# A change to a kernel

A Trainium2 kernel in Tile for eight cores. Each change is traced through the code before it is run; then its result is given, and at the end why.

## The inputs

From the reference program:

~~~python
D_MODEL = 1024
BATCH = 1
SEQ = 256
DEPTH = 2
CTX_LEN = 256
GRID_W = 64
HEAD_DIM = 64
ROPE_BASE = 10000.0
Q_BLOCK = 128
EPS = 1e-6
N_MOD = 9
N_BRANCH = 4
BRANCH_W = D_MODEL // 2
A_Q_HEADS = BRANCH_W // HEAD_DIM
A_KV_HEADS = 2
A_GROUP = A_Q_HEADS // A_KV_HEADS
B_CH = BRANCH_W
CONV_W = 31
C_HEADS = BRANCH_W // (2 * HEAD_DIM)
C_V_DIM = 2 * HEAD_DIM
D_GROUPS = 4
D_GROUP_CH = BRANCH_W // D_GROUPS
D_FF = 256 * ((8 * D_MODEL // 3 + 255) // 256)
ATTN_SCALE = HEAD_DIM ** -0.5
IN_SIZES = (A_Q_HEADS * HEAD_DIM, A_KV_HEADS * HEAD_DIM, A_KV_HEADS * HEAD_DIM,
            2 * B_CH,
            C_HEADS * 2 * HEAD_DIM, C_HEADS * 2 * HEAD_DIM, C_HEADS * C_V_DIM,
            D_GROUPS * D_GROUP_CH,
            N_BRANCH * D_MODEL)
IN_COLS = sum(IN_SIZES)
kernel_name = 'hybrid_prefix_dit_block'
_drawn_inputs = setup_float32
def setup_float32(seed: int = 0) -> dict:
    key = jax.random.key(0)
    ks = jax.random.split(key, 21)
    def nrm(k, shape, scale):
        return jax.random.normal(k, shape, jnp.float32) * scale
    return {
        'x': nrm(ks[0], (BATCH, SEQ, D_MODEL), 1.0),
        'c': nrm(ks[1], (BATCH, D_MODEL), 1.0),
        'ctx': nrm(ks[2], (BATCH, CTX_LEN, D_MODEL), 1.0),
        'c_ctx': nrm(ks[3], (D_MODEL,), 1.0),
        'ada_w': nrm(ks[4], (DEPTH, D_MODEL, N_MOD * D_MODEL), 0.5 * D_MODEL ** -0.5),
        'ada_b': nrm(ks[5], (DEPTH, N_MOD * D_MODEL), 0.01),
        'norm_g': 1.0 + nrm(ks[6], (DEPTH, 3, D_MODEL), 0.02),
        'ffn_w1': nrm(ks[7], (DEPTH, 2, D_MODEL, D_FF), D_MODEL ** -0.5),
        'ffn_w3': nrm(ks[8], (DEPTH, 2, D_MODEL, D_FF), D_MODEL ** -0.5),
        'ffn_w2': nrm(ks[9], (DEPTH, 2, D_FF, D_MODEL), D_FF ** -0.5),
        'w_in': nrm(ks[10], (DEPTH, D_MODEL, IN_COLS), D_MODEL ** -0.5),
        'qk_norm_a': 1.0 + nrm(ks[11], (DEPTH, 2, HEAD_DIM), 0.02),
        'conv_w': nrm(ks[12], (DEPTH, CONV_W, B_CH), CONV_W ** -0.5),
        'conv_b': nrm(ks[13], (DEPTH, B_CH), 0.01),
        'conv_ln_g': 1.0 + nrm(ks[14], (DEPTH, B_CH), 0.02),
        'conv_ln_b': nrm(ks[15], (DEPTH, B_CH), 0.01),
        'diff_lam': nrm(ks[16], (DEPTH, 4, HEAD_DIM), 0.1),
        'diff_subln_g': 1.0 + nrm(ks[17], (DEPTH, C_V_DIM), 0.02),
        'w_branch': nrm(ks[18], (DEPTH, N_BRANCH, BRANCH_W, D_MODEL), BRANCH_W ** -0.5),
        'w_out': nrm(ks[19], (DEPTH, D_MODEL, D_MODEL), D_MODEL ** -0.5),
        'final_g': 1.0 + nrm(ks[20], (D_MODEL,), 0.02),
    }
def setup_float32(seed=0):
    import zlib
    import numpy as np
    out = dict(_drawn_inputs(seed))
    spreads = {}
    factors = {'ada_b': 3.831,
     'norm_g': 6.366,
     'qk_norm_a': 8.0,
     'conv_b': 30.493,
     'conv_ln_g': 31.728,
     'conv_ln_b': 60.013,
     'diff_lam': 3.535,
     'diff_subln_g': 27.154,
     'final_g': 8.793}
    for name, (base, spread) in spreads.items():
        noise = np.random.default_rng([zlib.crc32(name.encode()), seed]).standard_normal(out[name].shape)
        drawn = base * np.exp(spread * noise) if base else spread * noise
        out[name] = jnp.asarray(drawn.astype(out[name].dtype))
    for name, factor in factors.items():
        out[name] = (out[name] * factor).astype(out[name].dtype)
    return out
def setup_inputs():
    return {k: jnp.asarray(v).astype(jnp.bfloat16) for k, v in setup_float32(0).items()}
~~~

## The kernel

This version passes the check below. Parts that the changes do not touch are left out, as marked.

~~~python
import math
import ml_dtypes
import numpy as np
import concourse.bass as bass
from concourse import mybir
from concourse.kernels.custom_comms import mesh
AF = mybir.ActivationFunctionType
OP = mybir.AluOpType
AX = mybir.AxisListType
BF = mybir.dt.bfloat16
F16 = mybir.dt.float16
F32 = mybir.dt.float32
I32 = mybir.dt.int32
SYNC = mybir.DependencyInfo(mybir.DependencyClass.Sync, mybir.DependencyReason.DATA)
RG = [list(range(8))]
EIGHT = ("core_a", "core_b", "hbm")
EPS = 1e-6
class _Event:
    def __init__(self):
        self.done, self.t = False, 0.0
    def set(self, t):
        self.done, self.t = True, t
class _Thread:
    def __init__(self, gen, prio, t):
        self.gen, self.prio, self.t = gen, prio, t
        self.need, self.end = None, _Event()
class _Order:
# ... lines 28 to 30 left out
        self.threads, self.cur = [], None
        self.banks = [0.0] * self.BANKS
    def spawn(self, gen, prio=None):
        th = _Thread(gen, self.cur.prio if prio is None else prio, self.cur.t if self.cur else 0.0)
        self._step(th)
        if not th.end.done:
            self.threads.append(th)
        return th.end
    def _step(self, th):
        old, self.cur = self.cur, th
# ... lines 41 to 44 left out
        self.cur = old
    def cost(self, e, d, lat=0.08):
        th = self.cur
        st = max(th.t, self.free[e])
        self.free[e] = st + d
        th.t = st + d + (0.0 if e == "P" else lat)
    def fill(self, gap):
        n = int(min(gap, 4.0) / 0.27)
        for _ in range(n):
            self.keep_warm()
        self.free["P"] += 0.27 * n
    def run(self):
        while self.threads:
            best = None
            for th in self.threads:
                n = th.need
                if isinstance(n, _Event):
                    if not n.done:
                        continue
                    st = max(th.t, n.t)
                elif n == "bank":
                    if len(self.banks) <= (0 if th.prio < 3 else 2):
                        continue
                    st = max(th.t, min(self.banks))
                else:
                    st = max(th.t, self.free[n])
# ... lines 71 to 74 left out
            _, th, st = best
# ... lines 76 to 112 left out
def _tables():
# ... lines 114 to 133 left out
    C, S = np.cos(a) / np.sqrt(128), np.sin(a) / np.sqrt(128)
    dc = np.zeros((128, 2, 128))
    for half in range(2):
# ... lines 137 to 142 left out
def kernel(tc, ins, outs):
# ... lines 144 to 152 left out
    hi = np.float32(EPS).astype(ml_dtypes.bfloat16)
# ... lines 154 to 156 left out
    es = contextlib.ExitStack()
    with es:
        cst = es.enter_context(tc.sbuf_pool(name="cst", bufs=1))
        wff = es.enter_context(tc.sbuf_pool(name="wff", bufs=2))
        wad = es.enter_context(tc.sbuf_pool(name="wad", bufs=2))
        wmx = es.enter_context(tc.sbuf_pool(name="wmx", bufs=2))
# ... lines 163 to 165 left out
        order = _Order()
        spawn, cost = order.spawn, order.cost
        V = _Eng(order, "V", nc.vector, 0.07, 0.00104)
        A = _Eng(order, "A", nc.scalar, 0.14, 0.00064)
        warm = pswarm.tile([128, 512], F32, name="warm")
        def keep_warm():
            nc.tensor.matmul(warm[:], ident, c16[:].rearrange("p a f -> p (a f)"), start=True, stop=True)
        order.keep_warm = keep_warm
        def bank():
            return psp.tile([128, 512], F32, name="ps")
        def ps():
            yield "bank"
# ... lines 178 to 187 stand in the diff
            yield
        dma = nc.sync.dma_start
        chain = []
        def wdma(out, in_, depth=2):
            i = nc.sync.dma_start(out=out, in_=in_)
            if len(chain) >= depth:
                tc.add_manual_dep(i.ins, chain[-depth].ins.name, SYNC, reason="weight pacing")
            chain.append(i)
        def bc(v):
            return v.unsqueeze(2).broadcast_to([128, 8, 32])
# ... lines 198 to 205 stand in the diff
        ada = {}
        def load_ada(l, j):
            t = wad.tile([128, 3072], BF, name="ada")
            for a in range(3):
                o = j * 3072 + a * 1024
# ... lines 211 to 219 stand in the diff
        dma(out=pA[0:72], in_=ins["ada_b"][0].rearrange("(r f) -> r f", f=128))
        dma(out=pA[72:120], in_=ins["norm_g"].rearrange("a b (r f) -> (a b r) f", f=128))
        dma(out=pA[120:128], in_=ins["final_g"].rearrange("(r f) -> r f", f=128))
        eps2 = cst.tile([2, 2, 256], BF, name="eps2")
        dma(out=eps2[:], in_=ep_d[:])
# ... lines 225 to 229 left out
        def load_ffn(l, i):
            w13 = wff.tile([128, 8, 2, 352], BF, name="w13")
            w2 = wff.tile([128, 3, 1024], BF, name="w2")
# ... lines 233 to 243 left out
        def sm(**kw):
            small.append(lambda: dma(**kw))
        sm(out=pB[0:72], in_=ins["ada_b"][1].rearrange("(r f) -> r f", f=128))
        sm(out=pB[72:74], in_=ins["qk_norm_a"].rearrange("a b f -> a (b f)"))
        sm(out=pB[74:76], in_=ins["diff_subln_g"][:, :])
        for i, nm in enumerate(("conv_b", "conv_ln_g", "conv_ln_b")):
            sm(out=pB[76 + 2 * i:78 + 2 * i, 0:64], in_=ins[nm][:, :])
        for l in range(2):
            cw = ins["conv_w"][l]
# ... lines 253 to 259 stand in the diff
        sm(out=cs[:], in_=cs_d[:])
        csh = cst.tile([128, 2, 128], F32, name="csh")
        sm(out=csh[:], in_=cs_d[:, :, bass.ds((pid % 2) * 128, 128)])
        dct = cst.tile([128, 128], F16, name="dct")
        sm(out=dct[:], in_=dc_d[:, bass.ds(pid % 2, 1), :].rearrange("p a f -> p (a f)"))
        dtt = cst.tile([128, 2, 2, 256], F16, name="dtt")
        sm(out=dtt[:], in_=dt_d[:])
        cb = cst.tile([1, 2, 64], BF, name="cb")
        sm(out=cb[:], in_=ins["conv_b"].rearrange("(o l) f -> o l f", o=1))
        mixw = {}
        def load_mix(l):
# ... lines 271 to 273 left out
            def part(start, n):
                nonlocal o
                wdma(out=w[:, :, o:o + n], in_=s[:, :, bass.ds(start, n)])
# ... lines 277 to 282 left out
            part((pid // 2) * 128 + 2816, 128)
            part(pid * 64, 64)
            part((pid // 4) * 64 + 512, 64)
# ... lines 286 to 305 stand in the diff
        PAR, MOD, NT, KV, DG, LAM, SG, hgb, yps, EV = {}, {}, {}, {}, {}, {}, {}, {}, {}, {}
        H = {s: cst.tile([128, 256], F32, name=f"h{s}") for s in (0, 1)}
        sil = cst.tile([128, 2], F32, name="silc")
        sc4 = cst.tile([128, 2, 2], F16, name="sc4")
        parT = cst.tile([128, 128], F32, name="parT")
        par2 = cst.tile([128, 128], F32, name="par2")
        GQ = cst.tile([128, 2], F32, name="gq")
        for s in (0, 1):
            yps[s] = cst.tile([128, 288], F16, name=f"yp{s}")
            nc.gpsimd.memset(yps[s][:], 0.0)
        def setup_a():
            yield from A.activation(sil[:], ccol[:], AF.Tanh, scale=0.5)
            yield from V.scalar_tensor_tensor(sil[:], sil[:], 1.0, ccol[:], OP.add, OP.mult)
            yield from V.tensor_scalar(sil[:], sil[:], 0.5, None, OP.mult)
            yield from V.tensor_copy(sc4[:, :, 0], sil[:])
            yield from V.tensor_tensor(sc4[:, :, 1], sil[:], sc4[:, :, 0], OP.subtract)
        def setup_x():
            p = yield from ps()
# ... lines 324 to 333 stand in the diff
            rel()
        def setup_b():
            p = yield from ps()
            yield "P"
            mm(p[:, 0:128], pB[:], ident, start=True, stop=True)
# ... lines 339 to 347 stand in the diff
            yield from V.tensor_reduce(sm_[:], pr[:], AX.X, OP.add)
            ex = act.tile([128, 2], F32, name="lex")
            yield from A.activation(ex[:], sm_[:], AF.Exp)
            lam = cst.tile([128, 1], F32, name=f"lam{l}")
# ... lines 352 to 357 stand in the diff
            hg = cst.tile([64, 2], F32, name=f"hg{l}")
# ... lines 359 to 366 stand in the diff
                    dg[:, j:j + 4], idt[:].unsqueeze(1).broadcast_to([128, 4, 64]), 0.5,
                    par2[:, 82 + 16 * l + j:86 + 16 * l + j].unsqueeze(2).broadcast_to([128, 4, 64]), OP.mult, OP.mult)
            DG[l] = dg
        def mods(l, j):
            t = ada[l, j]
            p = yield from ps()
# ... lines 373 to 377 left out
            yield from V.tensor_reduce(mine[:], p[:, 0:96].rearrange("p (f b) -> p f b", b=2), AX.X, OP.add)
            rel()
            ev = act.tile([128, 8, 48], F32, name="mev", bufs=1)
            mesh.tile_mesh_allgather_device(tc, ev[:], mine[:], "R p f -> S p R f", replica_groups=RG, stream="m")
            yield from wait(3.2 if (l, j) == (0, 0) else 5.5)
            red = act.tile([128, 3, 8, 2], F32, name="mred")
            yield from V.tensor_reduce(red[:].rearrange("p a b c -> p (a b c)"), ev[:].rearrange("p r f -> p f r"), AX.X, OP.add)
# ... lines 385 to 391 stand in the diff
            MOD[l, j] = m
        def rsqrt(v, P, N, tag, bufs):
            y = act.tile([P, N], F32, name="rqa", tag=tag, bufs=bufs)
            yield from V.tensor_scalar(y[:].bitcast(I32), v.bitcast(I32), -0.5, 1597463007.0, OP.mult, OP.add)
            a = act.tile([P, N], F32, name="rqt", tag=tag, bufs=bufs)
            yield from V.tensor_tensor(a[:], y[:], y[:], OP.mult)
            yield from V.tensor_tensor(a[:], a[:], v, OP.mult)
            q = act.tile([P, N], F32, name="rqb", tag=tag, bufs=bufs)
            yield from V.scalar_tensor_tensor(q[:], a[:], -10.0 / 3, a[:], OP.add, OP.mult)
# ... lines 401 to 407 stand in the diff
            for k in range(8):
                mm(p[:, 0:32], ones, sq[:, k * 32:(k + 1) * 32], start=(k == 0), stop=False)
            mm(p[:, 0:32], eps2[:, 0, 0:128], eps2[:, 1, 0:32], start=False, stop=True)
            r = yield from rsqrt(p[:, 0:32], 128, 32, "rq32", 8)
            rel()
            return r
        def norm_ag(s, l, j):
# ... lines 415 to 426 stand in the diff
            mesh.tile_mesh_allgather_device(tc, nt[:], n16[:], "R p f -> S p R f", replica_groups=RG, stream=f"s{s}")
            NT[s] = nt[:].rearrange("p r (c t) -> p r c t", t=32)
            yield from wait(3.4)
# ... lines 430 to 448 stand in the diff
                yield from A.activation(o, i, AF.Copy, scale=g)
            else:
                yield from V.tensor_scalar(o, i, g, None, OP.mult)
        def evac2(send, p, d, s, l, j):
# ... lines 453 to 458 stand in the diff
            yield EV["mod", l, 2 * i]
            w13, w2 = ffw[l, i]
            nt = NT[s]
            hh = act.tile([128, 3, 256], F16, name=f"hh{s}", bufs=1)
            def post(m, p):
                M = MS[m]
                st = act.tile([128, 256], F32, name="fsil", tag="t1k", bufs=10)
                yield from A.activation(st[0:M], p[0:M, 0:256], AF.Tanh, scale=0.5)
                yield from V.scalar_tensor_tensor(st[0:M], st[0:M], 1.0, p[0:M, 0:256], OP.add, OP.mult)
                yield from V.tensor_tensor(hh[0:M, m, :], st[0:M], p[0:M, 256:512], OP.mult)
                rel()
            ends = []
            for m in range(3):
                M = MS[m]
                p = yield from ps()
                for g in range(2):
                    yield "P"
                    for k in range(8):
                        mm(p[0:M, g * 256:(g + 1) * 256], w13[:, k, g, m * 128:m * 128 + M], nt[:, :, k, :],
                           start=(k == 0), stop=(k == 7))
# ... lines 479 to 500 stand in the diff
            nt = NT[s]
            p = yield from ps()
# ... lines 503 to 506 left out
            yield from A.activation(th[:], p[64:128, 0:256], AF.Tanh, scale=0.5)
            yp = yps[s]
            yield from V.scalar_tensor_tensor(yp[0:64, 15:271], th[:], 1.0, p[0:64, 0:256], OP.add, OP.mult)
# ... lines 510 to 519 left out
            st = act.tile([128, 2, 2], F32, name="cst2", bufs=2)
# ... lines 521 to 525 left out
            ev = act.tile([128, 8, 4], F32, name="cev", bufs=2)
# ... lines 527 to 529 left out
            yield from wait(2.6)
# ... lines 531 to 541 left out
            xn = act.tile([128, 2, 64], F16, name="cxn")
            for t in range(2):
                yield from A.activation(xn[:, t, :], yc[:, t * 64:(t + 1) * 64], AF.Identity, scale=rs[:, t:t + 1], bias=nm[:, t:t + 1])
            p = yield from ps()
            yield "P"
            for t in range(2):
                mm(p[0:64, t * 128:(t + 1) * 128], xn[:, t, :], ident, start=True, stop=True)
            th2 = act.tile([64, 256], F32, name="cth2", tag="t1k", bufs=10)
            u = act.tile([64, 256], F32, name="cu", tag="t1k", bufs=10)
# ... lines 551 to 569 stand in the diff
            t1 = act.tile([128, n], F32, name="rt1" + tag, tag="t1k", bufs=10)
            t2 = act.tile([128, n], F32, name="rt2" + tag, tag="t1k", bufs=10)
            yield from V.tensor_tensor(t1[:], src, cst_[:, 0, :], OP.mult)
            yield from V.tensor_tensor(t2[:], p2[:, 0:n], cst_[:, 1, :], OP.mult)
            rel()
            return t1, t2
        def kv_tiles(l):
            if l not in KV:
                ka = act.tile([64, 512], F16, name="ka", bufs=1)
# ... lines 579 to 582 left out
        def values(s, l):
            w = mixw[l][0]
            nt = NT[s]
            _, _, v = kv_tiles(l)
            p = yield from ps()
            for t in range(2):
                yield "P"
                for k in range(8):
                    for q in range(4):
                        mm(p[q * 32:q * 32 + 32, t * 192:(t + 1) * 192], nt[:, t * 4 + q, k, :],
                           w[:, k, OVA:OVA + 192], quarter=True, start=(k == 0), stop=(k == 7), tile_position=(0, q * 32))
            yield from A.copy(v[:, 2 * s:2 * s + 2, :].rearrange("p a f -> p (a f)"), p[:, 0:384])
            rel()
        def gqa_qk(s, l, queries, box):
            w = mixw[l][0]
            nt = NT[s]
            ka, _, _ = kv_tiles(l)
            so = s * 256
            p = yield from ps()
# ... lines 602 to 608 stand in the diff
            mm(p2[:, 0:256], blk, sq[:], start=True, stop=False)
            mm(p2[:, 0:256], eps2[:, 0, 0:128], eps2[:, 1, :], start=False, stop=True)
            rs = yield from rsqrt(p2[:, 0:256], 128, 256, "t1k", 10)
            rel()
            yield EV["const", l]
            gq = GQ[:, l:l + 1]
            if queries:
                qa = act.tile([64, 256], F16, name=f"qa{s}", bufs=1)
                box["qa"] = qa
# ... lines 618 to 629 left out
        def diff_k(s, l):
# ... lines 631 to 633 left out
            _, kc, _ = kv_tiles(l)
# ... lines 635 to 648 left out
        def diff_q(s, l, box):
# ... lines 650 to 660 left out
            if s == 0:
                t1, t2 = yield from rope(src, 128, csh, lo, "q")
                rel()
                yield from V.tensor_tensor(t1[:], t1[:], t2[:], OP.add)
                src = t1[:]
            yield from split((qc[:, 0, :], qc[:, 1, :]), src, lo)
            if s == 1:
                rel()
        def fourier(s, l, Y):
            w = mixw[l][0]
            nt = NT[s]
            p = yield from ps()
# ... lines 673 to 686 stand in the diff
            yield "P"
            for half in range(2):
                n = 0
                for t in range(2):
                    for a in range(2):
# ... lines 692 to 698 stand in the diff
            nt = NT[s]
            for n in range(0, 4, 2):
                p = yield from ps()
# ... lines 702 to 706 left out
                yield from A.activation(gt[:, n:n + 2, :].rearrange("p a f -> p (a f)"), p[:], AF.Tanh, scale=0.5)
                rel()
        def softmax(p, nk):
# ... lines 710 to 716 stand in the diff
            return e, sm_
        def diag(sc, k=None):
            d = act.tile([128, 128], F16, name="sdg", bufs=6)
            yield from V.tensor_scalar(d[:], ident, sc, k, OP.mult, *([OP.mult] if k else []))
            return d
        def attend_c(s, l, box, Y):
            qc = box["qc"]
            _, kc, v = KV[l]
            k0 = 0 if s == 0 else 256
            nk = 512 - k0
# ... lines 727 to 729 left out
            def one(a):
# ... lines 731 to 738 left out
                if a == 1:
                    yield EV["const", l]
                    yield from V.tensor_tensor(sm_[:], sm_[:], LAM[l][:], OP.mult)
                got[a] = e, (yield from diag(sm_[:]))
            x0 = spawn(one(0))
            yield from one(1)
            yield x0
            p = yield from ps()
            yield "P"
            for t in range(nt_):
# ... lines 749 to 762 stand in the diff
            yield from A.copy(o16[:], p[:, 0:128])
            rel()
            yield from V.tensor_scalar(ms[:], ms[:], 1.0 / 128, EPS, OP.mult, OP.add)
            rs = yield from rsqrt(ms[:], 128, 1, "rq1", 8)
            d = yield from diag(rs[:], 0.375)
# ... lines 768 to 774 stand in the diff
            ka, _, v = KV[l]
            k0 = 0 if s == 0 else 256
            nk = 512 - k0
            nt_ = nk // 128
            p = yield from ps()
            yield "P"
            mm(p[:, 0:nk], qa[:, a * 128:a * 128 + 128], ka[:, k0:512], start=True, stop=True)
            e, sm_ = yield from softmax(p[:, 0:nk], nk)
            rel()
            d = yield from diag(sm_[:])
            p = yield from ps()
            yield "P"
# ... lines 787 to 793 stand in the diff
            yield "P"
# ... lines 795 to 857 stand in the diff
            b = 3.5 if s else 1.5
            lead = 1
            parts = [spawn(gqa_qk(s, l, q, box), lead), spawn(diff_k(s, l), lead)]
            if q:
                parts.append(spawn(diff_q(s, l, box), lead + 0.5 * s))
            parts.append(spawn(values(s, l), lead))
            if q:
# ... lines 865 to 870 stand in the diff
            if not q:
                return
# ... lines 873 to 882 stand in the diff
                EV["mod", l, j] = _Event()
# ... lines 884 to 890 stand in the diff
            h = H[0]
            ha = act.tile([128, 256], F32, name="nha", tag="t1k", bufs=10)
            r = spawn(rstd_of_ev(h, rs_ := []))
            yield from V.scalar_tensor_tensor(b3(ha[:]), b3(h[:]), 0.375, bc(parT[:, 120:128]), OP.mult, OP.mult)
            yield r
            n16 = act.tile([128, 256], F16, name="n16")
            yield from V.tensor_tensor(b3(n16[:]), b3(ha[:]), rs_[0][:].unsqueeze(1).broadcast_to([128, 8, 32]), OP.mult)
            p = yield from ps()
            yield "P"
            for c in range(8):
# ... lines 901 to 910 stand in the diff
                    out=out[0].rearrange("(r t) (q d) -> q t r d", t=32, q=4)[q], in_=oe[q * 32:q * 32 + 32])
        def stream(s):
            yield EV["x"]
            for l in range(2):
                yield from norm_ag(s, l, 0)
                yield from ffn(s, l, 0)
# ... lines 917 to 921 left out
                yield from ffn(s, l, 1)
            yield from final()
        def mod_thread():
            def go(l, j):
                yield from mods(l, j)
                EV["mod", l, j].set(order.cur.t)
            yield from wait(10.5)
# ... lines 929 to 934 stand in the diff
            load_ada(0, 2)
            load_ffn(0, 1)
            load_ada(1, 0)
            yield from wait(16.0)
            yield from go(0, 2)
# ... lines 940 to 960 stand in the diff
        E = mybir.EngineType
        with tc.manual_schedule(engines={E.PE, E.DVE, E.Activation}):
            th = spawn(start(), 0)
            spawn(stream(1), 1)
            spawn(stream(0), 1.2)
            order.run()
            print('SIM', order.free)
        assert th.done
~~~

## The check

Each version is built for the chip and then run in the instruction-level simulator with its race detector on. The run must end, and the outputs must be finite and agree with the reference within bounds. A version can fail by a data race, a semaphore race, a deadlock, NaN or inf, wrong values, a read of memory that it has not written, or a refusal by the build. The simulator fills memory that was never written with NaN and refuses most reads of bytes that still belong to an earlier tile. Tile gives a tile its slot at its first write; tiles of one tag take their slots in the order in which the code first writes them, while other ready work may be reordered; a deadlock over slots is found when the kernel is built. The race detector takes semaphore waits and drains, with what follows from them, as order. Queue order serves between TensorE's matmuls and transposes, except in the row-tile case below; on another engine it does not order a compute instruction's write after an earlier compute instruction's read, whatever the distance. It also counts as data races, when nothing orders them, two engines on one PSUM bank and 32-partition quadrant, reads included; two matmuls from different row tiles of one tiling mode into one bank and quadrant; and two Pool instructions in which different Q7 cores both read or both write the same 16 partitions, the cores being counted from each operand's start partition. A wait on an engine's compute instruction covers its earlier compute instructions. Most reads of SBUF or PSUM bytes last written under another tensor's name are refused, padding included.

## Change 1, to the kernel above

~~~diff
--- before.py
+++ after.py
@@ -178,10 +178,10 @@
             return bank()
         def rel(n=1):
             order.banks += [order.cur.t] * n
-        def mm(o, lhsT, rhs, quarter=False, **kw):
+        def mm(o, lhsT, rhs, quarter=False, half=False, **kw):
             nc.tensor.matmul(o, lhsT, rhs, **kw)
             n = int(np.prod(rhs.shape[1:]))
-            cost("P", max(n / 1950.0, 0.03) / (4 if quarter else 1))
+            cost("P", max(n / 1950.0, 0.03) / (4 if quarter else 2 if half else 1))
         def wait(t):
             order.cur.t += t
             return
@@ -198,8 +198,11 @@
         def b3(ap):
             return ap.rearrange("p (c t) -> p c t", t=32)
         ccol = cst.tile([128, 2], BF, name="ccol")
-        nc.scalar.dma_start(out=ccol[:, 0:1], in_=ins["c"].rearrange("o p -> p o"))
-        nc.scalar.dma_start(out=ccol[:, 1:2], in_=ins["c_ctx"].rearrange("(p o) -> p o", o=1))
+        nc.gpsimd.dma_start(out=ccol[:, 0:1], in_=ins["c"].rearrange("o p -> p o"))
+        nc.gpsimd.dma_start(out=ccol[:, 1:2], in_=ins["c_ctx"].rearrange("(p o) -> p o", o=1))
+        xin = act.tile([64, 1024], BF, name="xin", tag="gt1", bufs=1)
+        nc.scalar.dma_start(out=xin[0:32], in_=ins["x"][0])
+        nc.scalar.dma_start(out=xin[32:64], in_=ins["ctx"][0])
         c16 = cst.tile([128, 4, 128], F16, name="c16")
         nc.scalar.dma_start(out=c16[:], in_=c16_d[:])
         ident, ones, blk, prot = (c16[:, i, :] for i in range(4))
@@ -211,9 +214,6 @@
                 wdma(out=t[:, a * 1024:(a + 1) * 1024], in_=ins["ada_w"][l, :, o:o + 1024], depth=4 if not l and not j else 2)
             ada[l, j] = t
         load_ada(0, 0)
-        xin = cst.tile([64, 1024], BF, name="xin")
-        dma(out=xin[0:32], in_=ins["x"][0])
-        dma(out=xin[32:64], in_=ins["ctx"][0])
         pA = cst.tile([128, 128], BF, name="pA")
         pB = cst.tile([128, 128], BF, name="pB")
         nc.gpsimd.memset(pB[:], 0.0)
@@ -253,7 +253,7 @@
             sm(out=pB[82 + 16 * l:97 + 16 * l, :].rearrange("j (o f) -> j o f", o=2),
                in_=cw[0:30].rearrange("(j o) f -> j o f", o=2))
             sm(out=pB[97 + 16 * l:98 + 16 * l, 0:64], in_=cw[30:31])
-        dl = cst.tile([128, 2, 4, 64], BF, name="dl")
+        dl = act.tile([128, 2, 4, 64], BF, name="dl", tag="gt0", bufs=1)
         sm(out=dl[:], in_=ins["diff_lam"].rearrange("a b f -> (a b f)").unsqueeze(0).broadcast_to([128, 512]).rearrange("p (a b f) -> p a b f", a=2, b=4))
         load_ada(0, 1)
         cs = cst.tile([128, 2, 256], F32, name="cs")
@@ -286,20 +286,20 @@
             part((pid // 2) * 128 + 1792, 128)
             part((pid // 2) * 128 + 2304, 128)
             part((pid // 2) * 128 + 3328, 128)
-            for n in range(4):
+            for n in (1, 3, 0, 2):
                 part(pid * 128 + 3840 + n * 1024, 128)
             wb = ins["w_branch"][l][:, :, bass.ds(pid * 128, 128)]
-            ab = wmx.tile([128, 8, 128], BF, name="wab")
+            aa = wmx.tile([128, 8, 128], BF, name="waa")
+            bb = wmx.tile([128, 8, 128], BF, name="wbb")
             dd = wmx.tile([128, 8, 128], BF, name="wdd")
             cc = wmx.tile([128, 4, 128], BF, name="wcc")
-            wdma(out=ab[0:64], in_=wb[0].rearrange("(r p) f -> p r f", p=64))
-            wdma(out=ab[64:128], in_=wb[1].rearrange("(r p) f -> p r f", p=64))
-            wdma(out=dd[0:64], in_=wb[3].rearrange("(r p) f -> p r f", p=64))
-            wdma(out=dd[64:128], in_=wb[3].rearrange("(r p) f -> p r f", p=64))
+            for t, n in ((bb, 1), (dd, 3), (aa, 0)):
+                for h in range(2):
+                    wdma(out=t[h * 64:h * 64 + 64], in_=wb[n].rearrange("(r p) f -> p r f", p=64))
             wdma(out=cc[:], in_=wb[2].rearrange("(r p) f -> p r f", p=128))
             wo = wmx.tile([128, 1024], BF, name="wo")
             wdma(out=wo[:], in_=ins["w_out"][l])
-            mixw[l] = (w, ab, dd, cc, wo)
+            mixw[l] = (w, aa, bb, cc, dd, wo)
         load_mix(0)
         while small:
             one_small()
@@ -324,10 +324,11 @@
             yield "P"
             for k in range(8):
                 mm(p[:, k * 64:(k + 1) * 64], xin[:, k * 128:(k + 1) * 128], ident[0:64, 0:64], start=True, stop=True)
-            for s in (0, 1):
+            for s in (1, 0):
                 yield from V.tensor_copy(b3(H[s][:]), p[:].rearrange("p (c t) -> p c t", t=64)[:, :, s * 32:s * 32 + 32])
             rel()
             p = yield from ps()
+            EV["x"].set(order.cur.t)
             yield "P"
             mm(p[:, 0:128], pA[:], ident, start=True, stop=True)
             yield from V.tensor_copy(parT[:], p[:, 0:128])
@@ -339,9 +340,9 @@
             yield from V.tensor_copy(par2[:], p[:, 0:128])
             rel()
             yield from V.tensor_scalar(GQ[:], par2[:, 72:74], 0.375, None, OP.mult)
-        def mix_consts(l):
+        def lambdas(l):
             li = 0.8 - 0.6 * math.exp(-0.3 * l)
-            pr = act.tile([128, 2, 64], F32, name="lpr", bufs=1)
+            pr = act.tile([128, 2, 64], F32, name="lpr", tag="t5h", bufs=6)
             dlv = dl[:, l].rearrange("p (a b) f -> p a b f", b=2)
             yield from V.tensor_tensor(pr[:], dlv[:, :, 0, :], dlv[:, :, 1, :], OP.mult)
             sm_ = act.tile([128, 2], F32, name="lsm")
@@ -352,6 +353,8 @@
             yield from V.tensor_tensor(lam[:], ex[:, 1:2], ex[:, 0:1], OP.subtract)
             yield from V.tensor_scalar(lam[:], lam[:], -li, None, OP.add)
             LAM[l] = lam
+        def mix_consts(l):
+            li = 0.8 - 0.6 * math.exp(-0.3 * l)
             sg = cst.tile([128, 1], F32, name=f"sg{l}")
             yield from V.tensor_scalar(sg[:], par2[:, 74 + l:75 + l], 1.0 - li, None, OP.mult)
             SG[l] = sg
@@ -359,8 +362,8 @@
             for a in range(2):
                 yield from V.tensor_scalar(hg[:, a:a + 1], par2[0:64, 78 + 2 * a + l:79 + 2 * a + l], 0.5, None, OP.mult)
             hgb[l] = hg
-            dg = cst.tile([128, 16, 64], F16, name=f"dg{l}")
-            idt = cst.tile([128, 64], F16, name=f"idt{l}")
+            dg = act.tile([128, 16, 64], F16, name="dg", bufs=1)
+            idt = act.tile([128, 64], F16, name="idt", bufs=1)
             yield from V.tensor_tensor(idt[:], ident[:, 0:64], ident[:, 64:128], OP.add)
             for j in range(0, 16, 4):
                 yield from V.scalar_tensor_tensor(
@@ -385,7 +388,7 @@
             bsrc = (parT if l == 0 else par2)[:, j * 24:(j + 1) * 24].rearrange("p (a b) -> p a b", b=8)
             m = cst.tile([128, 2, 3, 8], F32, name=f"mod{l}{j}")
             g = parT[:, 72 + (l * 3 + j) * 8:80 + (l * 3 + j) * 8]
-            for s in (0, 1):
+            for s in (1, 0):
                 yield from V.tensor_tensor(m[:, s], red[:, :, :, s], bsrc, OP.add)
                 yield from V.scalar_tensor_tensor(m[:, s, 1, :], m[:, s, 1, :], 1.0, g, OP.add, OP.mult)
             yield from V.tensor_scalar(m[:, :, 2, :], m[:, :, 2, :], 0.5 if j == 1 else 0.25, None, OP.mult)
@@ -401,7 +404,7 @@
             yield from V.scalar_tensor_tensor(q[:], q[:], 5.0, y[:], OP.add, OP.mult)
             return q
         def rstd_of(h):
-            sq = act.tile([128, 256], BF, name="nsq", tag="t5h", bufs=7)
+            sq = act.tile([128, 256], BF, name="nsq", tag="t5h", bufs=6)
             yield from A.activation(sq[:], h[:], AF.Square)
             p = yield from ps()
             yield "P"
@@ -415,12 +418,21 @@
             order.cur.prio = 0.2 * s if (l, j) != (0, 0) else 0.2 - 0.2 * s
             h = H[s]
             r = spawn(rstd_of_ev(h, rs_ := []))
-            yield EV["mod", l, j]
-            m = MOD[l, j]
             ha = act.tile([128, 256], F32, name="nha", tag="t1k", bufs=10)
-            yield from V.scalar_tensor_tensor(b3(ha[:]), b3(h[:]), 0.375, bc(m[:, s, 1, :]), OP.mult, OP.mult)
-            yield r
-            yield from V.tensor_tensor(b3(ha[:]), b3(ha[:]), rs_[0][:].unsqueeze(1).broadcast_to([128, 8, 32]), OP.mult)
+            if (l, j) == (0, 0):
+                yield r
+                rsb = rs_[0][:].unsqueeze(1).broadcast_to([128, 8, 32])
+                yield from V.scalar_tensor_tensor(b3(ha[:]), b3(h[:]), 0.375, rsb, OP.mult, OP.mult)
+                yield EV["mod", l, j]
+                m = MOD[l, j]
+                yield from V.tensor_tensor(b3(ha[:]), b3(ha[:]), bc(m[:, s, 1, :]), OP.mult)
+            else:
+                yield EV["mod", l, j]
+                m = MOD[l, j]
+                yield from V.scalar_tensor_tensor(b3(ha[:]), b3(h[:]), 0.375, bc(m[:, s, 1, :]), OP.mult, OP.mult)
+                yield r
+                rsb = rs_[0][:].unsqueeze(1).broadcast_to([128, 8, 32])
+                yield from V.tensor_tensor(b3(ha[:]), b3(ha[:]), rsb, OP.mult)
             n16 = act.tile([128, 256], F16, name="n16")
             yield from V.tensor_tensor(b3(n16[:]), b3(ha[:]), bc(m[:, s, 0, :]), OP.add)
             nt = act.tile([128, 8, 256], F16, name=f"nt{s}", bufs=1)
@@ -430,19 +442,18 @@
             order.cur.prio = 1.2 if s == 0 else (1.0 if (l, j) in ((0, 0), (0, 1)) else 2.0)
         def rstd_of_ev(h, box):
             box.append((yield from rstd_of(h)))
-        def exchange_add(s, l, j, send):
-            rc = act.tile([128, 8, 256], F16, name=f"rc{s}", tag="ye", bufs=2)
-            mesh.tile_mesh_alltoall_device(tc, rc[:], send[:], replica_groups=RG, stream=f"s{s}")
-            order.cur.prio = 0.2 * s if (l, j) != (0, 0) else 0.2 - 0.2 * s
-            yield from wait(3.3)
-            p = yield from ps()
-            yield "P"
+        def half_add(s, send, i, p):
+            rc = act.tile([128, 8, 128], F16, name=f"rc{s}", tag="ye", bufs=4)
+            mesh.tile_mesh_alltoall_device(tc, rc[:], send[:], replica_groups=RG, stream=f"{'st'[i]}{s}")
+            order.cur.prio = 0.2 * s
+            yield from wait(2.6)
+            yield "P"
+            o = slice(i * 128, i * 128 + 128)
             for r in range(8):
-                mm(p[:, 0:256], ident, rc[:, r, :], start=(r == 0), stop=(r == 7))
-            yield from V.tensor_tensor(H[s][:], H[s][:], p[:, 0:256], OP.add)
-            rel()
+                mm(p[:, o], ident, rc[:, r, :], start=(r == 0), stop=(r == 7))
+            yield from V.tensor_tensor(H[s][:, o], H[s][:, o], p[:, o], OP.add)
         def evac1(send, p, d, s, l, j):
-            o = send[:].rearrange("p s (c t) -> p c s t", t=32)[:, d]
+            o = send[:].rearrange("p s (c t) -> p c s t", t=32)[:, d % 4]
             i = p[:, (d % 2) * 256:(d % 2) * 256 + 256].rearrange("p (s t) -> p s t", t=32)
             g = MOD[l, j][:, s, 2, d:d + 1]
             if d % 2 == 0:
@@ -453,6 +464,30 @@
             e = spawn(evac1(send, p, d, s, l, j))
             yield from evac1(send, p, d + 1, s, l, j)
             yield e
+            rel()
+        def send_add(s, l, j, chunk, what):
+            halves = []
+            pr = []
+            def finish(i, ends, send):
+                for e in ends:
+                    yield e
+                if i:
+                    EV[what, s, l, j // 2].set(order.cur.t)
+                if not pr:
+                    pr.append((yield from ps()))
+                yield from half_add(s, send, i, pr[0])
+            for i in range(2):
+                send = act.tile([128, 8, 128], F16, name=f"sd{i}{s}", bufs=1)
+                ends = []
+                for jj in (2 * i, 2 * i + 1):
+                    p = yield from ps()
+                    yield "P"
+                    for c in range(2):
+                        chunk(p, c, 2 * jj + c)
+                    ends.append(spawn(evac2(send, p, 2 * jj, s, l, j)))
+                halves.append(spawn(finish(i, ends, send)))
+            for e in halves:
+                yield e
             rel()
         MS = (128, 128, 96)
         def ffn(s, l, i):
@@ -479,22 +514,12 @@
                 ends.append(spawn(post(m, p)))
             for e in ends:
                 yield e
-            send = act.tile([128, 8, 256], F16, name=f"sd{s}", bufs=1)
-            ends = []
-            for jj in range(4):
-                p = yield from ps()
-                yield "P"
-                for c in range(2):
-                    d = (2 * jj + c) * 128
-                    for m in range(3):
-                        M = MS[m]
-                        mm(p[:, c * 256:(c + 1) * 256], w2[0:M, m, d:d + 128], hh[0:M, m, :],
-                           start=(m == 0), stop=(m == 2))
-                ends.append(spawn(evac2(send, p, 2 * jj, s, l, 2 * i)))
-            for e in ends:
-                yield e
-            EV["ffn", s, l, i].set(order.cur.t)
-            yield from exchange_add(s, l, 2 * i, send)
+            def chunk(p, c, d):
+                for m in range(3):
+                    M = MS[m]
+                    mm(p[:, c * 256:(c + 1) * 256], w2[0:M, m, d * 128:d * 128 + 128], hh[0:M, m, :],
+                       start=(m == 0), stop=(m == 2))
+            yield from send_add(s, l, 2 * i, chunk, "ffn")
         OA, OVA, OVC, OQA, OQC, OKC, OD, OG = 0, 128, 192, 320, 448, 576, 704, 832
         def conv_part(s, l, Y):
             w = mixw[l][0]
@@ -551,19 +576,21 @@
             yield from A.activation(th2[:], p[0:64, 0:256], AF.Tanh, scale=hgb[l][:, 0:1], bias=hgb[l][:, 1:2])
             yield from V.tensor_scalar(u[:], p[0:64, 0:256], hgb[l][:, 0:1], hgb[l][:, 1:2], OP.mult, OP.add)
             rel()
-            yield from V.scalar_tensor_tensor(Y[64:128, 0:256], th2[:], 1.0, u[:], OP.add, OP.mult)
+            for a in range(2):
+                ts = slice(a * 128, a * 128 + 128)
+                yield from V.scalar_tensor_tensor(Y[0][a * 64:a * 64 + 64, 0:128], th2[:, ts], 1.0, u[:, ts], OP.add, OP.mult)
         def split(dst, src, lo):
             yield from A.copy(dst[0], src)
             if lo:
                 yield from V.tensor_tensor(dst[1], src, dst[0], OP.subtract)
         def rope(src, n, cst_, lo, tag):
-            hi = act.tile([128, n], F16, name="rhi" + tag, tag="t5h", bufs=7)
+            hi = act.tile([128, n], F16, name="rhi" + tag, tag="t5h", bufs=6)
             p2 = yield from ps()
             yield from A.copy(hi[:], src)
             yield "P"
             mm(p2[:, 0:n], prot, hi[:], start=True, stop=not lo)
             if lo:
-                lw = act.tile([128, n], F16, name="rlo" + tag, tag="t5h", bufs=7)
+                lw = act.tile([128, n], F16, name="rlo" + tag, tag="t5h", bufs=6)
                 yield from V.tensor_tensor(lw[:], src, hi[:], OP.subtract)
                 yield "P"
                 mm(p2[:, 0:n], prot, lw[:], start=False, stop=True)
@@ -602,7 +629,7 @@
             yield "P"
             for k in range(8):
                 mm(p[:, 0:256], w[:, k, OQA:OQA + 128], nt[:, :, k, :], start=(k == 0), stop=(k == 7))
-            sq = act.tile([128, 256], BF, name="qsq", tag="t5h", bufs=7)
+            sq = act.tile([128, 256], BF, name="qsq", tag="t5h", bufs=6)
             yield from A.activation(sq[:], p[:, 0:256], AF.Square)
             p2 = yield from ps()
             yield "P"
@@ -673,14 +700,14 @@
             yield "P"
             for k in range(8):
                 mm(p[:, 0:256], w[:, k, OD:OD + 128], nt[:, :, k, :], start=(k == 0), stop=(k == 7))
-            z = act.tile([128, 256], F16, name="dz", tag="t5h", bufs=7)
+            z = act.tile([128, 256], F16, name="dz", tag="t5h", bufs=6)
             yield from A.copy(z[:], p[:, 0:256])
             rel()
             p = yield from ps()
             yield "P"
             for t in range(2):
                 mm(p[:, t * 128:(t + 1) * 128], z[:, t * 128:(t + 1) * 128], dct[:], start=True, stop=True)
-            uv = act.tile([128, 2, 128], F16, name="duv", tag="t5h", bufs=7)
+            uv = act.tile([128, 2, 128], F16, name="duv", tag="t5h", bufs=6)
             yield from A.copy(uv[:].rearrange("p a f -> p (a f)"), p[:, 0:256])
             rel()
             p = yield from ps()
@@ -692,7 +719,7 @@
                         mm(p[half * 64:half * 64 + 64, 0:128], uv[:, t, a * 64:(a + 1) * 64],
                            dtt[:, a, t, half * 128:half * 128 + 128], start=(n == 0), stop=(n == 3))
                         n += 1
-            yield from A.copy(Y[:, 256:384], p[:, 0:128])
+            yield from A.copy(Y[0][:, 128:256], p[:, 0:128])
             rel()
         def gates(s, l, gt):
             w = mixw[l][0]
@@ -710,7 +737,7 @@
             mx = act.tile([128, 1], F32, name="smx", bufs=6)
             yield from V.tensor_reduce(mx[:], p, AX.X, OP.max)
             yield from V.tensor_scalar(mx[:], mx[:], -0.125, None, OP.mult)
-            e = act.tile([128, 512], F16, name="sme", bufs=5)
+            e = act.tile([128, nk], F16, name=f"sme{nk}", bufs=4 if nk == 512 else 3)
             sm_ = act.tile([128, 1], F32, name="sms", bufs=6)
             yield from A.activation(e[:, 0:nk], p, AF.Exp, scale=0.125, bias=mx[:], accum_out=sm_[:])
             yield from V.reciprocal(sm_[:], sm_[:])
@@ -749,14 +776,14 @@
                 ts = slice(t * 128, t * 128 + 128)
                 mm(p[:, ts], got[0][0][:, ts], got[0][1][:], start=True, stop=False)
                 mm(p[:, ts], got[1][0][:, ts], got[1][1][:], start=False, stop=True)
-            pt = act.tile([128, 512], F16, name="spt", bufs=3)
+            pt = act.tile([128, nk], F16, name=f"spt{s}", bufs=3)
             yield from A.copy(pt[:, 0:nk], p[:, 0:nk])
             rel()
             p = yield from ps()
             yield "P"
             for t in range(nt_):
                 mm(p[:, 0:128], pt[:, t * 128:t * 128 + 128], v[:, k0 // 128 + t, 64:192], start=(t == 0), stop=(t == nt_ - 1))
-            sq = act.tile([128, 128], F32, name="osq", tag="t5h", bufs=7)
+            sq = act.tile([128, 128], F32, name="osq", tag="t5h", bufs=6)
             ms = act.tile([128, 1], F32, name="oms")
             yield from A.activation(sq[:], p[:, 0:128], AF.Square, accum_out=ms[:])
             o16 = act.tile([128, 128], F16, name="o16")
@@ -768,7 +795,7 @@
             p = yield from ps()
             yield "P"
             mm(p[:, 0:128], o16[:], d[:], start=True, stop=True)
-            yield from V.tensor_scalar(Y[:, 384:512], p[:, 0:128], SG[l][:], None, OP.mult)
+            yield from V.tensor_scalar(Y[1][:, 128:256], p[:, 0:128], SG[l][:], None, OP.mult)
             rel()
         def attend_a(s, l, box, Y, a):
             qa = box["qa"]
@@ -787,7 +814,7 @@
             for t in range(nt_):
                 ts = slice(t * 128, t * 128 + 128)
                 mm(p[:, ts], e[:, ts], d[:], start=True, stop=True)
-            pt = act.tile([128, 512], F16, name="spt", bufs=3)
+            pt = act.tile([128, nk], F16, name=f"spt{s}", bufs=3)
             yield from A.copy(pt[:, 0:nk], p[:, 0:nk])
             rel()
             po = yield from ps()
@@ -795,63 +822,60 @@
             for t in range(nt_):
                 mm(po[0:64, 0:128], v[:, k0 // 128 + t, 0:64], pt[:, t * 128:t * 128 + 128],
                    start=(t == 0), stop=(t == nt_ - 1))
-            yield from A.copy(Y[0:64, a * 128:a * 128 + 128], po[0:64, 0:128])
-            rel()
-        def merge(s, l, Y, gt):
-            _, ab, dd, cc, wo = mixw[l]
-            ye = act.tile([128, 8, 512], F16, name="ye", tag="ye", bufs=2)
-            mesh.tile_mesh_allgather_device(tc, ye[:], Y[:], "R p f -> S p R f", replica_groups=RG, stream=f"s{s}")
-            yield from wait(5.4)
-            g = act.tile([128, 4, 256], F16, name="mg", bufs=1)
-            def gate(o, i, pp):
-                yield from V.scalar_tensor_tensor(o, i, 1.0, pp, OP.add, OP.mult)
-            p1, p2 = (yield from ps()), (yield from ps())
-            yield "P"
+            yield from A.copy(Y[1][a * 64:a * 64 + 64, 0:128], po[0:64, 0:128])
+            rel()
+        def gather(s, Y, i):
+            ye = act.tile([128, 8, 256], F16, name="ye", tag="ye", bufs=4)
+            mesh.tile_mesh_allgather_device(tc, ye[:], Y[i][:], "R p f -> S p R f", replica_groups=RG, stream=f"{'es'[i]}{s}")
+            yield from wait(3.2)
+            return ye
+        def packed(ps2, o, w, ye, c):
             for r in range(8):
-                mm(p1[:, 0:256], ab[0:64, r, :], ye[0:64, r, 0:256], start=(r == 0), stop=(r == 7))
-                mm(p2[:, 0:256], ab[64:128, r, :], ye[64:128, r, 0:256], start=(r == 0), stop=(r == 7))
-            def g01():
-                yield from gate(g[:, 0, :], gt[:, 0, :], p1[:, 0:256])
-                yield from gate(g[:, 1, :], gt[:, 1, :], p2[:, 0:256])
-            def g3():
-                yield from gate(g[:, 3, 0:128], gt[:, 3, 0:128], p1[:, 256:384])
-                yield from gate(g[:, 3, 128:256], gt[:, 3, 128:256], p2[:, 256:384])
-            def g2_(p3):
-                yield from gate(g[:, 2, :], gt[:, 2, :], p3[:, 0:256])
-                rel()
-            e1 = spawn(g01())
-            for r in range(8):
-                mm(p1[:, 256:384], dd[0:64, r, :], ye[0:64, r, 256:384], start=(r == 0), stop=(r == 7))
-                mm(p2[:, 256:384], dd[64:128, r, :], ye[64:128, r, 256:384], start=(r == 0), stop=(r == 7))
-            e2 = spawn(g3())
-            p3 = yield from ps()
-            yield "P"
-            for h in range(4):
-                mm(p3[:, 0:256], cc[:, h, :], ye[:, 2 * h:2 * h + 2, 384:512], start=(h == 0), stop=(h == 3))
-            yield from g2_(p3)
-            yield e1
-            yield e2
-            rel(2)
-            g2 = act.tile([128, 2, 256], F16, name="mg2", bufs=1)
-            yield from V.tensor_tensor(g2[:], g[:, 0:2, :], g[:, 2:4, :], OP.add)
-            mg = act.tile([128, 256], F16, name="mgo")
-            yield from V.tensor_tensor(mg[:], g2[:, 0, :], g2[:, 1, :], OP.add)
-            send = act.tile([128, 8, 256], F16, name=f"sd{s}", bufs=1)
+                for a in range(2):
+                    h = slice(a * 64, a * 64 + 64)
+                    mm(ps2[a][:, o:o + 128], w[h, r, :], ye[h, r, c:c + 128], half=True, start=(r == 0), stop=(r == 7))
+        def gate(g, gt, n, a, p):
+            t = slice(a * 128, a * 128 + 128)
+            yield from V.scalar_tensor_tensor(g[:, :, t], gt[:, n:n + 2, t], 1.0, p[:, 0:256].rearrange("p (n t) -> p n t", n=2), OP.add, OP.mult)
+            rel()
+        def early(s, l, Y, gt, ga, box):
+            _, _, bb, _, dd, _ = mixw[l]
+            ye = yield from gather(s, Y, 0)
+            p = [(yield from ps()), (yield from ps())]
+            yield "P"
+            packed(p, 0, bb, ye, 0)
+            packed(p, 128, dd, ye, 128)
+            g = act.tile([128, 2, 256], F16, name="mge", bufs=2)
+            yield ga
+            for a in range(2):
+                yield from gate(g, gt, 0, a, p[a])
+            e = act.tile([128, 256], F16, name="mgs", bufs=2)
+            yield from V.tensor_tensor(e[:], g[:, 0, :], g[:, 1, :], OP.add)
+            box["early"] = e
+        def merge(s, l, Y, gt, ev, box):
+            _, aa, _, cc, _, wo = mixw[l]
+            ye = yield from gather(s, Y, 1)
+            g = act.tile([128, 2, 256], F16, name="mg", bufs=2)
+            p = [(yield from ps()), (yield from ps())]
+            yield "P"
+            packed(p, 0, aa, ye, 0)
             ends = []
-            yield EV["mod", l, 1]
-            for jj in range(4):
-                p = yield from ps()
-                yield "P"
-                for c in range(2):
-                    d = (2 * jj + c) * 128
-                    mm(p[:, c * 256:(c + 1) * 256], wo[:, d:d + 128], mg[:], start=True, stop=True)
-                ends.append(spawn(evac2(send, p, 2 * jj, s, l, 1)))
+            for a in range(2):
+                for h in range(4):
+                    mm(p[a][:, 128:256], cc[:, h, :], ye[:, 2 * h + a, 128:256], start=(h == 0), stop=(h == 3))
+                ends.append(spawn(gate(g, gt, 2, a, p[a])))
             for e in ends:
                 yield e
-            EV["merge", s, l].set(order.cur.t)
-            yield from exchange_add(s, l, 1, send)
+            mg = act.tile([128, 256], F16, name="mgo")
+            yield from V.tensor_tensor(g[:, 0, :], g[:, 0, :], g[:, 1, :], OP.add)
+            yield ev
+            yield from V.tensor_tensor(mg[:], g[:, 0, :], box["early"][:], OP.add)
+            yield EV["mod", l, 1]
+            def chunk(p, c, d):
+                mm(p[:, c * 256:(c + 1) * 256], wo[:, d * 128:d * 128 + 128], mg[:], start=True, stop=True)
+            yield from send_add(s, l, 1, chunk, "merge")
         def mix(s, l):
-            Y = act.tile([128, 512], F16, name=f"Y{s}", bufs=1)
+            Y = [act.tile([128, 256], F16, name=f"Y{i}{s}", bufs=1) for i in range(2)]
             gt = act.tile([128, 4, 256], F16, name=f"gt{s}", bufs=1)
             box = {}
             q = s == 0 or l == 0
@@ -865,6 +889,11 @@
                 cv = spawn(conv_part(s, l, Y), b + 1)
                 fo = spawn(fourier(s, l, Y), b + 1)
                 ga = spawn(gates(s, l, gt), b + 1.5)
+                def after():
+                    yield cv
+                    yield fo
+                    yield from early(s, l, Y, gt, ga, box)
+                ea = spawn(after(), b + 1)
             for e in parts:
                 yield e
             EV["kv", s, l].set(order.cur.t)
@@ -873,10 +902,10 @@
             yield EV["kv", 1, l]
             at = [spawn(attend_c(s, l, box, Y), b)]
             at += [spawn(attend_a(s, l, box, Y, a), b) for a in range(2)]
-            for e in at + [cv, fo, ga]:
+            for e in at:
                 yield e
             order.cur.prio = 1 + s
-            yield from merge(s, l, Y, gt)
+            yield from merge(s, l, Y, gt, ea, box)
         EV["x"] = _Event()
         for l in range(2):
             for j in range(3):
@@ -884,7 +913,7 @@
             EV["const", l] = _Event()
             for s in (0, 1):
                 EV["kv", s, l] = _Event()
-                EV["merge", s, l] = _Event()
+                EV["merge", s, l, 0] = _Event()
                 for i in range(2):
                     EV["ffn", s, l, i] = _Event()
         def final():
@@ -901,10 +930,10 @@
                 q = c // 2
                 mm(p[q * 32:q * 32 + 32, (c % 2) * 128:(c % 2) * 128 + 128], n16[:, c * 32:(c + 1) * 32], ident,
                    start=True, stop=True, tile_position=(0, q * 32))
-            ob = act.tile([128, 256], BF, name="ob", bufs=1)
+            ob = act.tile([128, 256], BF, name="ob", tag="n16")
             yield from V.tensor_copy(ob[:], p[:, 0:256])
             rel()
-            oe = act.tile([128, 8, 256], BF, name="oe", tag="ye", bufs=2)
+            oe = act.tile([128, 8, 256], BF, name="oe", tag="ye", bufs=4)
             mesh.tile_mesh_allgather_device(tc, oe[:], ob[:], "R p f -> S p R f", replica_groups=RG, stream="s0")
             for q in range(4):
                 (nc.sync if q % 2 == 0 else nc.scalar).dma_start(
@@ -929,6 +958,8 @@
             yield from go(0, 1)
             order.cur.prio = 3
             yield from setup_b()
+            yield from lambdas(0)
+            yield from lambdas(1)
             yield from mix_consts(0)
             EV["const", 0].set(order.cur.t)
             yield EV["ffn", 0, 0, 0]
@@ -940,21 +971,20 @@
             load_ffn(1, 0)
             load_ada(1, 1)
             load_mix(1)
-            yield EV["merge", 1, 0]
+            yield EV["merge", 1, 0, 0]
             yield from go(1, 0)
             load_ada(1, 2)
             yield EV["ffn", 0, 0, 1]
             load_ffn(1, 1)
             yield from go(1, 1)
+            yield EV["merge", 0, 0, 0]
             yield from mix_consts(1)
             EV["const", 1].set(order.cur.t)
             yield EV["ffn", 1, 1, 0]
             yield from go(1, 2)
         def start():
             yield from setup_a()
-            e = spawn(setup_x())
-            yield e
-            EV["x"].set(order.cur.t)
+            spawn(setup_x())
             yield from mods(0, 0)
             EV["mod", 0, 0].set(order.cur.t)
             spawn(mod_thread(), 0)
~~~

### Trace

1. Inventory, in order.
- `mm`: `half` changes only the cost model.
- `ccol` DMAs move to gpsimd. `xin` becomes an `act` tile with tag `gt1`, loaded on scalar.
- `dl` goes to tag `gt0`.
- `load_mix`: gate weights in order 1,3,0,2; new `waa`, `wbb`.
- `setup_x`: sets `EV["x"]` itself, and `start` no longer waits for it.
- `lambdas` is split off. `lpr` joins `t5h` (7 to 6). `dg`, `idt` become single `act` slots.
- `norm_ag`: new order for (0,0).
- `half_add`, `send_add`, `evac1`: exchange in two 128-column halves, streams s/t, tag `ye` with 4 slots.
- `Y` becomes two [128,256] tiles. `early`/`merge` gather each separately.
- Softmax tiles are sized by `nk`; `spt` per stream.
- `final`: `ob` shares tag `n16`. `mix_consts(1)` waits for `EV["merge", 0, 0, 0]`.

2. `xin`, `dl`. `xin` is 1024*2 = 2048 B per partition, as is `gt1` (4*256*2); `dl` is 1024 B. Both DMAs come before any `gates`, so they are first on their tags. `xin` is read by the eight matmuls in `setup_x`; `H` and norm (0,0) follow from it, long before `gates(1,0)`. `dl` is read in `lambdas`, which `mod_thread` runs after `go(0,1)`; is that after the first write of `gt0`? `gates(0,0)` needs a norm that waits for `EV["mod", 0, 1]`, then an allgather with `wait(3.4)`, while `lambdas` is a few short V operations at prio 3. The line giving the pick order is left out. It is a small slot-deadlock risk.

3. `parT`. With `start` no longer waiting, can `mods(0,0)` read `parT` before its write is traced? `mods` does its matmuls, a reduce, the gather and `wait(3.2)` before `bsrc`. `setup_x` needs 8*0.033 + 2 copies + one matmul + one copy, about 1.5 us of model time. The write is traced first. `EV["x"]` is set after both `H` copies, which is all `stream` needs then.

4. `norm_ag` (0,0): h*0.375*rs, then `bc(m[:, s, 1, :])`, then the add: the same product. `yield r` precedes `rs_[0]`. Closed.

5. Gate order. `gt` indices 0..3 now hold branches 1,3,0,2. `early` uses `gt[:, 0:2]` with `bb` at columns 0:128 and `dd` at 128:256, branches 1 and 3. `merge` uses 2:4 with `aa` and `cc`, branches 0 and 2. Matched.

6. `Y` layout. Conv: a=0 puts tokens 0:128 in `Y[0][0:64, 0:128]`, a=1 tokens 128:256 in rows 64:128. Fourier: half 0 rows 0:64, half 1 rows 64:128. `Y[1]`: `attend_a` by a, `attend_c` in 128:256. All 128x256 elements of both tiles are written. `packed` reads rows h of both operands into `ps2[a]`; both halves of `aa`, `bb`, `dd` are loaded by `for h in range(2)`. C: old `2*h:2*h+2` spanned the two token halves; now `2*h + a` goes to `p[a]`. Correct.

7. Row tiles. Does `packed` put rows 0:64 and 64:128 into one bank? a=0 goes to `ps2[0]`, a=1 to `ps2[1]`, separate PSUM tiles; two live tiles never share a bank. The `cc` matmuls into `p[a]` use all 128 rows, another tiling mode. `start` at 128:256 clears the bank's bits only after the 0:128 group ended at r=7; the Trainium skill's PSUM page says that clear leaves data alone.

8. Halves. i=0: d=0..3; i=1: d=4..7 with `d % 4`; the 4 chunks of 32 fill 128 columns. `H[s][:, o]` with o=128i matches c=4i..4i+3. Both halves share bank `pr[0]`: the V add of half 0 and the matmuls of half 1 touch one bank. They are accesses of one tensor, so the same-bank dependency serialises them; the r loop has no yield, so groups never interleave. `for e in halves` precedes `rel()`.

9. Could both `finish` threads see `pr` empty and take two banks? `finish(0)` waits at "bank" only when none is free; `finish(1)` arrives after two further evacuations, each with a `rel()`. If it happened, the spare tile is never written and only one count leaks. That is a model leak, not wrong data.

10. Events. `EV[what, s, l, j // 2]`: j=0 gives 0, j=2 gives 1, merge j=1 gives 0; all keys exist and all waits use them. `dg` for l=1 is rewritten after `EV["merge", 0, 0, 0]`; conv of stream 1 in layer 1 is skipped by `q`. Layer-0 stream 0 needs nothing of const 1, so there is no cycle.

11. Slots. `sme512` has 4 for four users of s=0. `sme256` has 3 for four users of s=1: does the fourth Exp hang? An earlier `e` is released through reciprocal, diag (V) and a matmul (P), with no ACT instruction between. One cycle would be the fourth reciprocal ahead of those diags on V; Exps are about 0.3 us apart and earlier diags come first in model time. `spt{s}` has 3 for 3 users. `ye` has 4 slots: per stream at most two gathers or two `rc`, the latter after the gathers are read. `ob` follows the matmuls that read `n16`. The t5h users left out cannot be counted.

12. Streams. Late gather, half 0 and norm share s0 or s1 sequentially; t and e are separate for what overlaps. What `mesh` does with a stream name is not printed.

13. Legality and space. `gate` and the half add have one PSUM input each. The ACT copy `po[0:64]` to rows 64:128 starts at a quadrant. Space: minus 2 (`xin`), 1 (`dl`), 2 (`dg`), 0.1 (`idt`), 0.5 (`lpr`), 0.5 (t5h), 0.5 (`ob`); plus 4 (`wbb` twice), 2 (gates), 0.5 and 1.5 (softmax): about +1.4 KiB. `ye`: 2*8 KiB equals 4*4 KiB. The total cannot be formed.

14. Weighing. Values, layout and ordering close. What remains is possible only: a slot cycle in `sme256` or `gt0`, or a bank-count stall. The riskiest new access is the shared bank in `half_add`, closed by its being one tile with unbroken r loops. The forecast is a pass, with deadlock the next likeliest.

Verdict before the run: it passes the check (chance of passing: 66 in 100).

### Result

The version passed the check.

## Why change 1 passed

A near version deadlocked:

~~~text
concourse.bass_interp.DeadlockException: Deadlock detected!
Tile mg_1578 (needed by I-1678, InstTensorScalarPtr from kernel.py::93) is waiting for a slot of tag 'mg' (without tag= or offset=, a tile's tag is its name) of pool 'act' (bufs=1); all of that tag's slots are held by mg_1551.
Tile ada_2035 (needed by I-2036, InstDMACopy from kernel.py::192) is waiting for a slot of tag 'ada' (without tag= or offset=, a tile's tag is its name) of pool 'wad' (bufs=2); all of that tag's slots are held by ada_1734, ada_779.
If the tiles on a line above must be live at the same time, raise bufs= for their tag or give some of them another tag.
[cut]
~~~

From that version to this one (the hunks that bear on the fault; 2 others are left out):

~~~diff
--- before.py
+++ after.py
@@ -830,20 +830,24 @@
             yield from wait(3.2)
             return ye
-        def packed(p, o, w, ye, c):
+        def packed(ps2, o, w, ye, c):
             for r in range(8):
                 for a in range(2):
                     h = slice(a * 64, a * 64 + 64)
-                    mm(p[:, o + a * 128:o + a * 128 + 128], w[h, r, :], ye[h, r, c:c + 128], half=True, start=(r == 0), stop=(r == 7))
+                    mm(ps2[a][:, o:o + 128], w[h, r, :], ye[h, r, c:c + 128], half=True, start=(r == 0), stop=(r == 7))
+        def gate(g, gt, n, a, p):
+            t = slice(a * 128, a * 128 + 128)
+            yield from V.scalar_tensor_tensor(g[:, :, t], gt[:, n:n + 2, t], 1.0, p[:, 0:256].rearrange("p (n t) -> p n t", n=2), OP.add, OP.mult)
+            rel()
         def early(s, l, Y, gt, ga, box):
             _, _, bb, _, dd, _ = mixw[l]
             ye = yield from gather(s, Y, 0)
-            p = yield from ps()
+            p = [(yield from ps()), (yield from ps())]
             yield "P"
             packed(p, 0, bb, ye, 0)
-            packed(p, 256, dd, ye, 128)
+            packed(p, 128, dd, ye, 128)
             g = act.tile([128, 2, 256], F16, name="mge", bufs=2)
             yield ga
-            yield from V.scalar_tensor_tensor(g[:].rearrange("p a f -> p (a f)"), gt[:, 0:2, :].rearrange("p a f -> p (a f)"), 1.0, p[:], OP.add, OP.mult)
-            rel()
+            for a in range(2):
+                yield from gate(g, gt, 0, a, p[a])
             e = act.tile([128, 256], F16, name="mgs", bufs=2)
             yield from V.tensor_tensor(e[:], g[:, 0, :], g[:, 1, :], OP.add)
@@ -852,22 +856,19 @@
             _, aa, _, cc, _, wo = mixw[l]
             ye = yield from gather(s, Y, 1)
-            g = act.tile([128, 2, 256], F16, name="mg", bufs=1)
-            p = yield from ps()
-            p3 = yield from ps()
+            g = act.tile([128, 2, 256], F16, name="mg", bufs=2)
+            p = [(yield from ps()), (yield from ps())]
             yield "P"
             packed(p, 0, aa, ye, 0)
-            def ga():
-                yield from V.scalar_tensor_tensor(g[:, 0, :], gt[:, 2, :], 1.0, p[:, 0:256], OP.add, OP.mult)
-                rel()
-                yield ev
-                yield from V.tensor_tensor(g[:, 0, :], g[:, 0, :], box["early"][:], OP.add)
-            e1 = spawn(ga())
-            for h in range(4):
-                mm(p3[:, 0:256], cc[:, h, :], ye[:, 2 * h:2 * h + 2, 128:256], start=(h == 0), stop=(h == 3))
-            yield from V.scalar_tensor_tensor(g[:, 1, :], gt[:, 3, :], 1.0, p3[:, 0:256], OP.add, OP.mult)
-            rel()
-            yield e1
+            ends = []
+            for a in range(2):
+                for h in range(4):
+                    mm(p[a][:, 128:256], cc[:, h, :], ye[:, 2 * h + a, 128:256], start=(h == 0), stop=(h == 3))
+                ends.append(spawn(gate(g, gt, 2, a, p[a])))
+            for e in ends:
+                yield e
             mg = act.tile([128, 256], F16, name="mgo")
-            yield from V.tensor_tensor(mg[:], g[:, 0, :], g[:, 1, :], OP.add)
+            yield from V.tensor_tensor(g[:, 0, :], g[:, 0, :], g[:, 1, :], OP.add)
+            yield ev
+            yield from V.tensor_tensor(mg[:], g[:, 0, :], box["early"][:], OP.add)
             yield EV["mod", l, 1]
             def chunk(p, c, d):
~~~

Two places carried the risk, both in the gated merge.

The first is the slot count. `merge` writes `g` through `gate`, and the slot is freed only after `mg[:]` is computed on VectorE, behind `yield ev`. The layer-0 merges of the two streams can overlap. The near version gave `mg` `bufs=1`, and its message says `mg_1578`, needed by an `InstTensorScalarPtr`, waits while `mg_1551` holds the only slot. Likely the second merge's first gate stood on VectorE ahead of the instructions that finish with the first `g`. The `ada` line is likely a consequence. Here `g = act.tile([128, 2, 256], F16, name="mg", bufs=2)` gives both a slot. Stream 1 returns at `if not q` in layer 1, so the tag has three users in all.

The second is `packed`. The near version put row halves 0:64 and 64:128 into one bank with interleaved `start` groups. The check counts that as a PSUM race. By the Trainium skill's PSUM page, the second `start` also clears the first group's bits, losing a partial sum without an error. The build stopped earlier, so this is not run. `ps2[a][:, o:o + 128]` separates the banks, and the second group starts after the first ends.

On a chip. No chip run of this version is shown, and a pass in the simulator leaves that open.

The trace in hindsight. The forecast was right. Step 7 decided the bank question and holds; steps 5, 6 and 8 hold too.

Step 11 counts slots but never reaches `mg`, `mge` or `mgs`, though the near version deadlocked on `mg`.

Step 11 is false in "with no ACT instruction between": in `attend_c` the matmuls read `got[0]` and `got[1]`, so the first `e` also waits for the second Exp on ScalarE. Two attend_a users can still free slots.

Step 2 is false in "a few short V operations": `lambdas` also has an `AF.Exp` activation.

Step 13's +1.4 KiB recounts. The pass settles the slot doubts on `sme256`, `gt0` and `t5h` for this build, since a slot deadlock is found when the kernel is built. Step 2's pick order, the t5h users and step 12's mesh streams rested on left-out lines.

To carry over. When a change makes two streams share a one-slot tag in a manually ordered schedule, check that the second tile's first write cannot precede the first tile's last read on the same engine. When matmuls are packed by row halves, check that each half has its own PSUM bank.
